# A change to a kernel

A Trainium2 kernel in raw Bass. Each change is traced through the code before it is run; then its result is given, and at the end why.

## The inputs

From the reference program:

~~~python
D_MODEL = 1024
BATCH = 1
SEQ = 1024
DEPTH = 1
DEC_BATCH = 8
DEC_SEQ = 1
PAST_LEN = 8192
PAGE_SIZE = 128
MIX_WIDTH = D_MODEL
SB_WIDTH = MIX_WIDTH // 2
SSM_WIDTH = MIX_WIDTH - SB_WIDTH
SB_HEAD_DIM = 64
SB_HEADS = SB_WIDTH // SB_HEAD_DIM
SB_BIAS_INIT = -8.0
SSM_GROUP = 16
SSM_GROUPS = SSM_WIDTH // SSM_GROUP
SSM_STATE = 64
D_FF = 2816
N_MEM = 256
X_HEADS = 4
X_HEAD_DIM = D_MODEL // X_HEADS
Q_BLOCK = 128
EPS = 1e-6
DT_MIN = 0.001
DT_MAX = 0.1
A_RE_CLIP = -1e-4
kernel_name = 'hymba_stickbreak_s5_macaron_step'
F32 = jnp.float32
~~~

The reference program's inputs, by name, type and shape:

~~~text
x_prompt: float32 [1, 1024, 1024]
x_sample: float32 [8, 1, 1024]
cache_k: float32 [1, 640, 128, 8, 64]
cache_v: float32 [1, 640, 128, 8, 64]
state_ssm_re: float32 [1, 8, 32, 64]
state_ssm_im: float32 [1, 8, 32, 64]
cache_mem_k: float32 [1, 8, 256, 4, 256]
cache_mem_v: float32 [1, 8, 256, 4, 256]
page_table: int32 [8, 64]
mem_prompt: float32 [1, 256, 1024]
g_ffn1: float32 [1, 1024]
w_ffn1_gate: float32 [1, 1024, 2816]
w_ffn1_up: float32 [1, 1024, 2816]
w_ffn1_down: float32 [1, 2816, 1024]
g_mix: float32 [1, 1024]
w_in: float32 [1, 1024, 2048]
sb_bias: float32 [1, 8]
ssm_a_re: float32 [1, 32, 64]
ssm_a_im: float32 [1, 32, 64]
ssm_log_dt: float32 [1, 32]
ssm_b_re: float32 [1, 32, 64, 16]
ssm_b_im: float32 [1, 32, 64, 16]
ssm_c_re: float32 [1, 32, 16, 64]
ssm_c_im: float32 [1, 32, 16, 64]
ssm_d: float32 [1, 512]
w_glu: float32 [1, 512, 512]
b_glu: float32 [1, 512]
g_sb_out: float32 [1, 512]
g_ssm_out: float32 [1, 512]
w_out: float32 [1, 1024, 1024]
g_xattn: float32 [1, 1024]
g_mem: float32 [1, 1024]
w_xq: float32 [1, 1024, 1024]
w_xk: float32 [1, 1024, 1024]
w_xv: float32 [1, 1024, 1024]
w_xo: float32 [1, 1024, 1024]
g_ffn2: float32 [1, 1024]
w_ffn2_gate: float32 [1, 1024, 2816]
w_ffn2_up: float32 [1, 1024, 2816]
w_ffn2_down: float32 [1, 2816, 1024]
g_final: float32 [1024]
~~~

## The kernel

This version passes the check below. Parts that the changes do not touch are left out, as marked.

~~~python
import math
from contextlib import ExitStack
import concourse.bass as bass
from concourse import mybir
from concourse.alu_op_type import AluOpType as ALU
F32 = mybir.dt.float32
F32R = mybir.dt.float32r
I32 = mybir.dt.int32
ACT = mybir.ActivationFunctionType
AX = mybir.AxisListType
ds = bass.ds
P = 128
# ... lines 13 to 15 left out
NS = 8
NT = NP + NS
D = 1024
# ... lines 19 to 26 left out
class Stream:
    def __init__(self, k, name, width=D):
        self.k, self.width = k, width
        self.landed = [k.sem(f"{name}_landed{r}") for r in range(RAW_RING)]
        self.hi_done = k.sem(f"{name}_hi_done")
        self.lo_done = k.sem(f"{name}_lo_done")
    def credits_dve(self, dve):
        dve.sem_inc(self.lo_done, RAW_RING)
    def load(self, eng, n, c, src, shape=None):
        eng.wait_ge(self.lo_done, n + 1)
        dst = self.k.raw[:, c % RAW_RING, 0:self.width]
        if shape:
            dst = dst.rearrange("p (k m) -> p k m", k=shape)
        eng.dma_start(dst, src).then_inc(self.landed[c % RAW_RING], 16)
# ... lines 41 to 66 left out
class Norm:
    def __init__(self, k, name, tiles, src, blocks, gain, hi, lo, square, tmp, root, aux, banks, first=None):
        self.first = first or (lambda t: 0)
        self.k, self.tiles, self.src, self.blocks, self.gain = k, tiles, src, blocks, gain
        self.hi, self.lo, self.square, self.tmp, self.root, self.aux, self.banks = hi, lo, square, tmp, root, aux, banks
        self.squared, self.summed, self.rooted, self.inverse, self.scaled, self.hi_done, self.lo_done = (
            k.sem(f"{name}_{s}") for s in ("squared", "summed", "rooted", "inverse", "scaled", "hi_done", "lo_done"))
# ... lines 74 to 143 left out
class Late:
    def __init__(self, k, name, tiles, src, gain, hi, lo, square, acc, root, mean, banks):
        self.k, self.tiles, self.src, self.gain = k, tiles, src, gain
        self.hi_, self.lo_, self.square_, self.acc, self.root, self.mean_, self.banks = hi, lo, square, acc, root, mean, banks
        self.hi_done, self.lo_done, self.squared, self.added, self.summed, self.averaged, self.rooted, self.inverse = (
            k.sem(f"{name}_{s}") for s in ("hi_done", "lo_done", "squared", "added", "summed", "averaged", "rooted", "inverse"))
# ... lines 150 to 152 left out
    def count(self):
# ... lines 154 to 207 left out
class Project:
    def __init__(self, k, name, count, src, hi, lo, tiles, banks, blocks=KD, late=None):
        self.k, self.count, self.src, self.hi_, self.lo_, self.late = k, count, src, hi, lo, late
        self.tiles, self.banks, self.blocks = tiles, banks, blocks
        self.w = Stream(k, name, blocks * P)
        self.summed = k.sem(f"{name}_summed")
        self.drained = k.sem(f"{name}_drained")
        assert 6 * len(tiles) % len(banks) == 0 and (count < 12 or count % 6 >= 3)
# ... lines 216 to 227 left out
    def credits_drain(self, eng):
        eng.sem_inc(self.drained, len(self.banks))
    def act(self, act, drain=None, ahead=True):
        T = len(self.tiles)
# ... lines 232 to 271 left out
        T = len(self.tiles)
# ... lines 273 to 285 left out
        T = len(self.tiles)
# ... lines 287 to 301 left out
        self.units(pe, step)
# ... lines 303 to 312 stand in the diff
    def chunks(self, t):
        span = NS * self.PERIOD
        return range(min(t, span) * NS * self.CHUNKS // span, min(t + 1, span) * NS * self.CHUNKS // span)
    def sample(self, t, after):
        b, rest = divmod(t - after + 1, self.PERIOD)
# ... lines 318 to 334 stand in the diff
        self.values = a["cache_v"].rearrange("g p n -> p g n")
        self.kt = k.at(f"{name}_kt", [P, self.KR, self.KC * 512])
        self.vt = k.at(f"{name}_vt", [P, self.VR, 512])
        self.q = k.at(f"{name}_q", [P, 512])
        self.z = k.at(f"{name}_z", [P, 512])
        self.zb = k.at(f"{name}_zb", [P, 512])
        self.e = k.at(f"{name}_e", [P, 512])
        self.w = k.at(f"{name}_w", [P, 512])
        self.mask = k.at(f"{name}_mask", [P, 512])
        self.own = k.at(f"{name}_own", [P, 512])
        self.later_sb = self.own
        self.tri = k.at(f"{name}_tri", [P, P])
        self.bias = k.at(f"{name}_bias", [P, NS])
        self.pages = k.at(f"{name}_pages", [1, NS * self.PAGES], I32)
        self.tables_in = k.sem(f"{name}_tables_in")
        self.consts = k.sem(f"{name}_consts")
        self.q_in = k.sem(f"{name}_q_in")
        self.k_in = [k.sem(f"{name}_k_in{r}") for r in range(self.KR)]
# ... lines 353 to 358 stand in the diff
        self.sums = k.sem(f"{name}_sums")
        self.later = k.sem(f"{name}_later")
        self.within = k.sem(f"{name}_within")
        self.logw = k.sem(f"{name}_logw")
        self.weighted = k.sem(f"{name}_w_done")
        self.v_used = k.sem(f"{name}_v_used")
        self.own_done = k.sem(f"{name}_own_done")
        self.columns_done = k.sem(f"{name}_columns")
        self.stored = k.sem(f"{name}_stored")
    def load_tables(self, sp):
        sp.dma_start(self.pages[:, :], self.k.a["page_table"].rearrange("b g -> (b g)").rearrange("(a n) -> a n", a=1)).then_inc(self.tables_in, 16)
        sp.dma_start(self.bias[:, :], self.k.a["sb_bias"].rearrange("(a n) -> a n", a=1).to_broadcast([P, NS])).then_inc(self.tables_in, 16)
        sp.wait_ge(self.tables_in, 32)
# ... lines 372 to 378 stand in the diff
            sp.dma_start(self.q[:, :], self.k.qs_dram[b:b + 1, :].to_broadcast([P, 512])).then_inc(self.q_in, 16)
        for j in range(self.KC):
            at = b * self.PAGES + c * self.KC + j
            page = sp.value_load(self.pages[0:1, at:at + 1], min_val=0, max_val=639)
            sp.dma_start(self.kt[:, n % self.KR, j * 512:(j + 1) * 512], self.keys[:, ds(page, 1), :]).then_inc(self.k_in[n % self.KR], 16)
    def prepare(self, pool):
        pool.memset(self.tri[:, :], 1.0).then_inc(self.consts, 1)
        pool.memset(self.mask[:, :], 1.0).then_inc(self.consts, 1)
        pool.wait_ge(self.consts, 2)
        pool.affine_select(out=self.tri[:, :], in_=self.tri[:, :], compare_op=ALU.is_ge, fill=0.0, base=0,
                           pattern=[[-1, P]], channel_multiplier=1).then_inc(self.consts, 1)
        for c in range(4):
            rows = self.mask[32 * c:32 * c + 32, :]
            pool.wait_ge(self.consts, 3 + 2 * c)
            pool.affine_select(out=rows, in_=rows, compare_op=ALU.is_ge, fill=0.0, base=512 * c,
                               pattern=[[1, 512]], channel_multiplier=-64).then_inc(self.consts, 1)
            pool.wait_ge(self.consts, 4 + 2 * c)
            pool.affine_select(out=rows, in_=rows, compare_op=ALU.is_ge, fill=0.0, base=63 - 512 * c,
                               pattern=[[-1, 512]], channel_multiplier=64).then_inc(self.consts, 1)
        pool.wait_ge(self.consts, 11)
        pool.wait_ge(self.tables_in, 32)
    def load_v(self, pool, n):
        if n >= self.VR:
            pool.wait_ge(self.v_used, n // 4 - self.VR // 4 + 1)
        page = pool.value_load(self.pages[0:1, n:n + 1], min_val=0, max_val=639)
        pool.dma_start(self.vt[:, n % self.VR], self.values[:, ds(page, 1), :]).then_inc(self.v_in[n % self.VR], 16)
    def score(self, v, n):
# ... lines 406 to 413 left out
        v.wait_ge(self.k_in[r], (n // self.KR + 1) * 32)
        v.tensor_tensor(keys, keys, q, ALU.mult).then_inc(self.k_times_q, 1)
    def score_heads(self, v, n):
        c, r = n % 32, n % self.KR
# ... lines 418 to 425 stand in the diff
        v.scalar_tensor_tensor(out=view(self.zb), in0=view(self.z), scalar=0.125,
                               in1=self.bias[:, :].rearrange("p (a h) -> p a h", a=1).to_broadcast([P, self.PAGES, NS]),
                               op0=ALU.mult, op1=ALU.add).then_inc(self.biased, 1)
    def softplus(self, v, b):
        v.wait_ge(self.kept, b * 3 + 3)
        v.scalar_tensor_tensor(out=self.e[:, :], in0=self.zb[:, :], scalar=0.0, in1=self.e[:, :], op0=ALU.max,
                               op1=ALU.add).then_inc(self.softplus_done, 1)
# ... lines 433 to 439 stand in the diff
            v.tensor_tensor_scan(self.later_sb[:, last - 8 + h::-8], self.k.ones[:, 0:self.PAGES - 1],
                                 self.k.ps[7][:, last + h:8 + h - 1:-8] if h else self.k.ps[7][:, last:7:-8],
# ... lines 442 to 448 left out
    def own_heads(self, v, b):
        v.wait_ge(self.v_used, (b + 1) * 16)
        v.wait_ge(self.logw, 2 * min(b + 2, NS))
        if b == 0:
            v.wait_ge(self.consts, 11)
        v.tensor_tensor(self.own[:, :], self.k.ps[6][:, :], self.mask[:, :], ALU.mult).then_inc(self.own_done, 1)
    def log_keep(self, act, b):
# ... lines 456 to 459 left out
        act.activation(self.e[:, :], self.zb[:, :], ACT.Abs).then_inc(self.kept, 1)
        act.wait_ge(self.kept, b * 3 + 1)
        act.activation(self.e[:, :], self.e[:, :], ACT.Exp, scale=-1.0).then_inc(self.kept, 1)
        act.wait_ge(self.kept, b * 3 + 2)
# ... lines 464 to 472 stand in the diff
                       ACT.Copy).then_inc(self.stored, 1)
    def page_sums(self, pe, b):
# ... lines 475 to 477 left out
        pe.matmul(self.k.ps[7][:, :], self.k.ones[:, :], self.e[:, :], start=True, stop=True).then_inc(self.sums, 1)
    def within_page(self, pe, b):
        if b == 0:
            pe.wait_ge(self.consts, 11)
        pe.wait_ge(self.later, b * 9 + 9)
        pe.matmul(self.k.ps[7][:, :], self.tri[:, :], self.e[:, :], start=True, stop=True).then_inc(self.within, 1)
    def weigh(self, pe, n):
        b, quad = divmod(n, 16)
        if quad == 0:
            pe.wait_ge(self.weighted, b + 1)
            if b:
                pe.wait_ge(self.stored, b)
        for c in range(4):
            p = n * 4 + c
            pe.wait_ge(self.v_in[p % self.VR], (p // self.VR + 1) * 16)
            i = pe.matmul(self.k.ps[6][32 * c:32 * c + 32, :], self.w[:, quad * 32:(quad + 1) * 32], self.vt[:, p % self.VR],
                          start=quad == 0, stop=quad == 15)
        i.then_inc(self.v_used, 1)
    def columns(self, pe, b):
        pe.wait_ge(self.own_done, b + 1)
        for j in range(4):
# ... lines 499 to 504 stand in the diff
        self.ctx = ExitStack()
        self.cursor = (nc.sbuf_base + 31) // 32 * 32
        self.persistent()
    def sem(self, name):
        return self.nc.alloc_semaphore(name=name)
    def at(self, name, shape, dt=F32):
# ... lines 511 to 516 left out
    def persistent(self):
# ... lines 518 to 525 left out
        self.ones = self.at("ones", [P, P])
        self.gains = self.at("gains", [P, 7, KD])
        self.b_glu = self.at("b_glu", [P, 4])
        self.osT = self.at("osT", [P, 4, NS])
        self.psum = self.ctx.enter_context(nc.psum_tensor("banks", [P, 8 * 512], F32))
        self.ps = [self.psum[:, b * 512:(b + 1) * 512] for b in range(8)]
        self.arena = self.cursor
        self.ssm_angle, self.ssm_ck, self.ssm_gt, self.ssm_rot, self.ssm_states = 13, 60, 66, 210, 28
        scratch = lambda name, shape: nc.dram_tensor(name, shape, F32).ap()
        self.ck_dram = [scratch(f"ck{i}_scratch", [P, 16 * 9 * 16]) for i in range(2)]
        self.gm_dram = [scratch(f"gm{i}_scratch", [P, 2048]) for i in range(2)]
        self.rot_dram = [scratch(f"rot{i}_scratch", [P, 2048]) for i in range(2)]
        self.kg_dram = scratch("kg_scratch", [16, 32 * P])
        self.smalls_dram = scratch("smalls_scratch", [P, 560])
# ... lines 540 to 545 stand in the diff
        T, L, C, G = 16, 8, 16, 32
        SAMPLES = KD * NS
# ... lines 548 to 575 left out
        rows = place("a_rows", [P, 4, P], 62)
# ... lines 577 to 607 left out
        at = {item: n for n, item in enumerate(order)}
# ... lines 609 to 621 left out
        with nc.Block() as block:
            @block.sync
            def _(sp):
                sp.dma_start(xs[:, :], a["x_sample"]).then_inc(q["x_in"], 16)
                for n in range(len(units)):
                    if n >= RING:
                        sp.wait_ge(q["used"], n - RING + 1)
# ... lines 629 to 640 left out
            def _(pool):
                pool.memset(self.ones[:, :], 1.0).then_inc(q["consts"], 1)
                pool.memset(self.ident[:, :], 0.0).then_inc(q["consts"], 1)
                pool.wait_ge(q["consts"], 2)
                pool.affine_select(out=self.ident[:, :], in_=self.ident[:, :], compare_op=ALU.not_equal,
                                   fill=1.0, base=0, pattern=[[-1, P]], channel_multiplier=1).then_inc(q["consts"], 1)
# ... lines 647 to 677 left out
            def _(act):
# ... lines 679 to 703 left out
                def squares(tb):
                    act.wait_ge(xp_in[tb % 4], 16 * (tb // 4 + 1))
                    for h in range(2):
# ... lines 707 to 709 left out
                        act.activation(unused[:, :], xp[:, tb % 4, h * 512:(h + 1) * 512], ACT.Square,
                                       accum_out=ss[:, tb, h:h + 1]).then_inc(q["p_squared"], 1)
# ... lines 712 to 774 left out
            def _(v):
# ... lines 776 to 940 left out
                def normed(t):
                    part = slice(t * 512, (t + 1) * 512)
# ... lines 943 to 964 left out
            def _(pe):
# ... lines 966 to 1039 left out
                for n in range(NFF):
# ... lines 1041 to 1047 left out
                    i.then_inc(q["used"], 1)
# ... lines 1049 to 1075 left out
                for c in range(8):
# ... lines 1077 to 1083 left out
                    i.then_inc(q["used"], 1)
# ... lines 1085 to 1087 left out
    def ffn1(self):
        nc, a, ps = self.nc, self.a, self.ps
        self.cursor = self.arena
        name, tiles, gate, up, down = "ffn", PROMPT_TILES, a["w_ffn1_gate"], a["w_ffn1_up"], a["w_ffn1_down"]
        T, N, GROUPS, DOWNS, DR = 2, NP, FF // 256, 2 * KD, 2
        plan = Timetable()
# ... lines 1094 to 1122 left out
        with nc.Block() as block:
            @block.sync
            def _(sp):
                def load(n):
                    if n < GROUPS * 6:
                        src, parts = weight_unit(n)
                        w.load(sp, n, n % 6, src, parts)
# ... lines 1130 to 1134 left out
                for t in ticks:
                    for n in split_in(t):
                        load(n + RAW_RING)
                    for n in plan.chunks(t):
                        if n + d.KR < NS * plan.CHUNKS:
                            d.load_k(sp, n + d.KR)
            @block.gpsimd
            def _(pool):
# ... lines 1143 to 1149 stand in the diff
            @block.scalar
            def _(act):
# ... lines 1152 to 1154 left out
                def hi(n, free, used):
# ... lines 1156 to 1161 left out
                def g_hi_tile(i, f, t):
                    act.wait_ge(g_done, i * (2 * T) + (f * T + t + 1 + T))
                    act.wait_ge(down_ps, i * DOWNS + 1)
                    act.activation(ghi[:, f, t * 512:(t + 1) * 512], gt[:, t], ACT.Copy).then_inc(g_hi, 1)
                def beside(t):
                    if (b := plan.sample(t, plan.KEEP)) is not None:
# ... lines 1168 to 1174 stand in the diff
                    base = i * (2 * T)
                    if at == 0:
# ... lines 1177 to 1179 left out
                    elif at == 1:
# ... lines 1181 to 1191 left out
                    elif at == 6:
                        silu_tile(i, 1, 1)
                        hi(i * 6 + 5, gate_ps, base + 2 * T)
                    elif at == 7:
                        g_hi_tile(i, 1, 0)
                    elif at == 8:
# ... lines 1198 to 1205 stand in the diff
                v.sem_inc(g_done, T)
                v.sem_inc(g_lo, T)
# ... lines 1208 to 1215 left out
                def g_lo_tile(i, f, t):
                    v.wait_ge(g_hi, i * (2 * T) + (f * T + t + 1))
                    part = slice(t * 512, (t + 1) * 512)
                    v.tensor_tensor(glo[:, f, part], gt[:, t], ghi[:, f, part].bitcast(F32), ALU.subtract).then_inc(g_lo, 1)
                def beside(t):
                    if (b := plan.sample(t, plan.SOFT)) is not None:
                        d.softplus(v, b)
                    if (b := plan.sample(t, plan.LATER)) is not None:
# ... lines 1224 to 1230 stand in the diff
                    x = self.xT[:, k, tile * 512:(tile + 1) * 512]
                    v.wait_ge(down_ps, i * DOWNS + (m + 2))
                    v.scalar_tensor_tensor(out=x, in0=ps[DOWN[m % DR]], scalar=0.5, in1=x, op0=ALU.mult,
                                           op1=ALU.add).then_inc(drained, 1)
                for t in ticks:
                    i, at = divmod(t, plan.PER_GROUP)
                    chunks = iter(plan.chunks(t))
                    tiles_down = iter(range(4 * (at - 8), 4 * (at - 7)) if at >= 8 else ())
                    def drain_next():
                        m = next(tiles_down, None)
                        if m is not None:
                            drain(i, m)
                    def score_next():
                        n = next(chunks, None)
# ... lines 1245 to 1251 stand in the diff
                    elif at in (7, 8):
                        g_tile(i, 1, at - 7)
# ... lines 1254 to 1270 left out
            def _(pe):
                pe.sem_inc(down_ps, 1)
                def unit_tile(i, c, t):
# ... lines 1274 to 1278 left out
                    for k in range(KD):
                        last = three_passes(pe, ps[bank], self.whi[c % 3][:, k * P:(k + 1) * P],
                                            self.wlo[c % 3][:, k * P:(k + 1) * P], hhi[:, k, t * 512:(t + 1) * 512],
                                            hlo[:, k, t * 512:(t + 1) * 512], k == 0, k == KD - 1)
                    last.then_inc(up_ps if is_up else gate_ps, 1)
# ... lines 1284 to 1295 left out
                    j.then_inc(down_ps, 1)
# ... lines 1297 to 1303 stand in the diff
                    if (b := plan.sample(t, plan.TRI)) is not None:
                        d.within_page(pe, b)
                for t in ticks:
                    i, at = divmod(t, plan.PER_GROUP)
# ... lines 1308 to 1315 left out
    def ffn(self, name, tiles, gate, up, down, gain):
        nc, a, ps = self.nc, self.a, self.ps
        self.cursor = self.arena
        T = len(tiles)
# ... lines 1320 to 1361 left out
        with nc.Block() as block:
# ... lines 1363 to 1484 left out
            def _(pe):
                pe.sem_inc(down_ps, 1)
                def unit(i, c):
                    f, is_up = divmod(c, 2)
                    w.ready(pe, i * 6 + c)
                    for t, (t0, n) in enumerate(tiles):
                        pe.wait_ge(up_r if is_up else gate_r, i * (2 * T) + (f * T + t + 1))
                        bank = (UP if is_up else GATE)[t]
                        for k in range(KD):
                            if isinstance(i, int) and i == 0 and c == 0:
                                late.operand(pe, t, k)
                            last = three_passes(pe, ps[bank][:, 0:n], self.whi[c % 3][:, k * P:(k + 1) * P],
# ... lines 1497 to 1550 left out
    def attention(self):
        nc, a, o, ps = self.nc, self.a, self.o, self.ps
# ... lines 1553 to 1570 left out
        S = {n: self.sem(f"at_{n}") for n in names}
        stores = [self.sem(f"at_stores{r}") for r in range(2)]
        def chunks(s):
            n = (s % BLOCKS + 1) * P
            return [(n0, min(n, n0 + HALF)) for n0 in range(0, n, HALF)]
# ... lines 1576 to 1588 left out
        with nc.Block() as block:
# ... lines 1590 to 1599 left out
            def _(pool):
                pool.memset(hide[:, :], 0.0).then_inc(S["consts"], 1)
                pool.wait_ge(S["consts"], 1)
                pool.affine_select(out=hide[:, :], in_=hide[:, :], compare_op=ALU.is_gt, fill=MASKED, base=0,
                                   pattern=[[-1, P]], channel_multiplier=1).then_inc(S["consts"], 1)
                pool.memset(keep[:, :, :, EDGE:EDGE + 4], 1.0).then_inc(S["edges"], 1)
            @block.scalar
            def _(act):
# ... lines 1608 to 1628 left out
                def take(item):
                    n = number[item]
                    act.wait_ge(S["turned"], n + 1)
                    if item[0] == "rows":
# ... lines 1633 to 1637 left out
                        rows = (ktm, vtm)[which]
# ... lines 1639 to 1664 left out
            def _(v):
                v.wait_ge(S["edges"], 1)
                for s in range(STEPS):
                    t, n = s % SLOTS, chunks(s)[-1][1]
                    m = first_chunk[s + 1]
                    for h in range(2):
                        v.wait_ge(S["kept"], 2 * m - 1 + h)
                        back = keep[:, t, h, NP - 1:(NP - n - 1 if n < NP else None):-1]
                        v.tensor_tensor_scan(back, back, back, 1.0, ALU.mult, ALU.min).then_inc(S["scanned"], 1)
                    for h in range(2):
                        v.wait_ge(S["chance"], 2 * m - 1 + h)
                        v.wait_ge(S["scanned"], 2 * s + h + 1)
                        v.tensor_tensor(w[:, t, h, 0:n], w[:, t, h, 0:n], keep[:, t, h, NP - n + 1:NP + 1],
                                        ALU.mult).then_inc(S["weighted"], 1)
            @block.tensor
            def _(pe):
                def scores(s, c):
# ... lines 1682 to 1684 left out
                    last = n1 == (qb + 1) * P
                    if m >= 2:
                        pe.wait_ge(S["chance"], 2 * (m - 1))
                    for h in range(2):
                        rows = slice(h * 64, h * 64 + 64)
# ... lines 1690 to 1696 left out
                def turn(item):
                    n = number[item]
                    if n >= 2:
# ... lines 1700 to 1702 left out
                        else:
                            pe.wait_ge(S["taken"], sum(x[0] == "turn" for x in items[:n - 1]))
# ... lines 1705 to 1709 left out
                    else:
                        _, s, h, c = item
                        n0, n1 = chunks(s)[c]
                        pe.wait_ge(S["weighted"], 2 * s + h + 1)
# ... lines 1714 to 1717 left out
                def values(s):
# ... lines 1719 to 1723 left out
                    pe.wait_ge(S["taken"], sum(x[0] == "turn" for x in items[:number[of_step(s)[-1]] + 1]))
# ... lines 1725 to 1730 left out
                pe.wait_ge(S["consts"], 4)
# ... lines 1732 to 1744 left out
    def ssm(self):
        nc, a, o, ps = self.nc, self.a, self.o, self.ps
        T, L, C, G = 16, 8, 16, 32
        XW, SW = P + 40, P + 1
        place = self.place
# ... lines 1750 to 1760 left out
        pw = smalls[:, 0:288].rearrange("p (i k t) -> p i k t", i=2, k=L + 1)
        m8 = smalls[:, 288:304]
# ... lines 1763 to 1775 stand in the diff
                 "split_lo", "gated")
        q = {n: self.sem(f"s_{n}") for n in names}
        groups_of = lambda i: slice(i // 2 * 8 + i % 2, i // 2 * 8 + 8, 2)
        quads, kinds = 0, {}
        for kind, n in (("U", 8), ("X", 11), ("gsum", 16), ("final", 1), ("y", 8), ("ysample", 8), ("turn", 9)):
            kinds[kind] = quads
            quads += n
# ... lines 1783 to 1788 stand in the diff
                for i in range(2):
                    sp.dma_start(gm[i][:, :, :].rearrange("p t n -> p (t n)"), self.gm_dram[i]).then_inc(q["gm_in"], 16)
# ... lines 1791 to 1794 left out
                    sp.dma_start(ck[i][:, :, :, :].rearrange("p t k c -> p (t k c)"), self.ck_dram[i]).then_inc(q["ck_in"], 16)
                sp.wait_ge(q["cleared"], 2)
# ... lines 1797 to 1802 stand in the diff
                for j, dst in enumerate(("ssm_re_sample", "ssm_im_sample")):
                    sp.dma_start(o[dst].rearrange("b (t x) -> (b t) x", x=P), srows[:, 2 + j]).then_inc(q["ystores"], 16)
                sp.wait_ge(q["taken"], kinds["turn"])
                glu.sp(sp)
                sp.wait_ge(q["ystores"], 64)
            @block.gpsimd
# ... lines 1809 to 1814 stand in the diff
                def take(kind, i, out, in_, func=ACT.Copy, last=True, **kw):
                    act.wait_ge(q["quad"], kinds[kind] + i + 1)
                    ins = act.activation(out, in_, func, **kw)
                    if last:
# ... lines 1819 to 1826 left out
                for i in range(16):
# ... lines 1828 to 1830 left out
                    take("gsum", i, gsm[:, :, i], b[:, :, XW - NS:XW])
                take("final", 0, srows[0:T, 0:2].rearrange("p i x -> p (i x)"), bank("final", 0)[0:T, 0:2 * P], last=False)
                take("final", 0, srows[:, 2:4].rearrange("p i x -> p (i x)"), bank("final", 0)[:, 2 * P:4 * P])
                for i in range(8):
                    take("y", i, yg[:, :, :].rearrange("p l (g c) -> p g l c", c=C)[:, groups_of(i)],
                         bank("y", i).rearrange("p (g l c) -> p g l c", g=4, l=L), ACT.Gelu_apprx_tanh)
# ... lines 1837 to 1842 stand in the diff
                act.wait_ge(q["taken"], kinds["turn"] + 9)
                act.wait_ge(q["ystores"], 64)
                act.activation(ghi[:, :, :], gT[:, :, :], ACT.Copy).then_inc(q["split_hi"], 1)
# ... lines 1846 to 1854 left out
            def _(v):
# ... lines 1856 to 1878 left out
                v.wait_ge(q["taken"], kinds["gsum"] + 16)
# ... lines 1880 to 1900 left out
                    tt(sn[:, i], sn[:, i], gsm[:, i].rearrange("p t b -> p b t"), ALU.add)
# ... lines 1902 to 1907 stand in the diff
                def gated(n, c, tt_, t0, size, bank_):
# ... lines 1909 to 1914 left out
            def _(pe):
                def quad(kind, i):
# ... lines 1917 to 1920 left out
                def done(ins):
                    ins.then_inc(q["quad"], 1)
# ... lines 1923 to 1928 left out
                pe.wait_ge(q["taken"], kinds["X"])
# ... lines 1930 to 1937 left out
                pe.wait_ge(q["taken"], kinds["gsum"])
                pe.wait_ge(q["gm_in"], 32)
                for t_ in range(T):
                    b = quad("gsum", t_)
                    for j in range(2):
# ... lines 1943 to 1948 stand in the diff
                    turn(b[0:T, i * P:(i + 1) * P], sn[:, 2 + i, 0], self.ident[:, :])
# ... lines 1950 to 1954 left out
                for kind in ("y", "ysample"):
                    for i in range(8):
                        b = quad(kind, i)
                        for m in range(4):
# ... lines 1959 to 1968 left out
                            mm(out, x, toep[:, g, 0:steps * C], start=True, stop=False)
# ... lines 1970 to 1975 stand in the diff
                    for m in range(4):
                        ins = turn(b[:, m * P:(m + 1) * P], yg[:, l, m * P:(m + 1) * P], self.ident[:, :])
                    done(ins)
                b = quad("turn", 8)
# ... lines 1980 to 1982 left out
                pe.wait_ge(q["taken"], kinds["turn"] + 9)
                pe.wait_ge(q["split_lo"], 1)
                glu.pe(pe)
    def place(self, name, shape, kb, dt=F32, ring=False):
        off = (self.ring_start if ring else self.arena) + int(kb * 1024) // 32 * 32
        size = 4
        for n in shape[1:]:
            size *= n
        assert off + size <= (self.ring_end if ring else self.nc.sbuf_usable_end), name
        return self.nc.alloc_sbuf_tensor_at(name, shape, dt, offset=off)
    def memory(self):
        nc, a, o, ps = self.nc, self.a, self.o, self.ps
        NM = 256
        place = self.place
        rows = place("m_rows", [P, 2, D], 0)
# ... lines 1998 to 2013 left out
        with nc.Block() as block:
            @block.sync
            def _(sp):
                sp.dma_start(rows[:, :, :], a["mem_prompt"].rearrange("(b p) n -> p b n", p=P)).then_inc(rows_in, 16)
# ... lines 2018 to 2023 left out
            def _(act):
                proj.credits_drain(act)
                proj.act_ahead(act)
                for i in range(4):
                    act.wait_ge(mT_ps, i + 1)
                    act.activation(mT[:, 2 * i:2 * i + 2].rearrange("p k n -> p (k n)"), ps[4 + i], ACT.Copy).then_inc(mT_sb, 1)
                act.wait_ge(mT_sb, 4)
                norm.act(act)
                def drain(n, c, t, t0, size, bank):
                    dst = (self.mkT, mvT)[c % 2]
                    act.activation(dst[:, ds(proj.half, 1), :], ps[bank][:, 0:size].rearrange("p (a n) -> p a n", a=1),
                                   ACT.Copy).then_inc(proj.drained, 1)
                proj.act(act, drain, ahead=False)
                for i in range(8):
                    act.wait_ge(turned, i + 1)
                    j, b, half = i // 4, i // 2 % 2, i % 2
                    act.activation((mk, self.mv)[j][:, b, half * 512:(half + 1) * 512], ps[4 + i % 4], ACT.Copy).then_inc(out_sb, 1)
# ... lines 2041 to 2101 left out
        place = self.place
# ... lines 2103 to 2117 left out
        nc, a, place = self.nc, self.a, self.place
# ... lines 2119 to 2147 left out
    def cross(self):
        nc, a, ps, place = self.nc, self.a, self.ps, self.place
# ... lines 2150 to 2162 left out
        mask = place("c_mask", [32, D], 137.5)
# ... lines 2164 to 2170 left out
        with nc.Block() as block:
            @block.sync
            def _(sp):
                def load(n):
                    if n >= 4:
                        if n - 4 < NS:
                            sp.wait_ge(q["reduced"], n - 3)
                        else:
                            sp.wait_ge(q["v_used"], n - 4 - NS + 1)
                    src = a["cache_mem_k" if n < NS else "cache_mem_v"][n % NS].rearrange("(b p) n -> p b n", p=P)
                    sp.dma_start(cache[:, n % 4], src).then_inc(cache_in[n % 4], 16)
# ... lines 2182 to 2194 left out
            def _(pool):
# ... lines 2196 to 2199 left out
                pool.affine_select(out=m3, in_=m3, compare_op=ALU.is_ge, fill=0.0, base=0, pattern=[[-8, HEADS], [0, NM]],
                                   channel_multiplier=1).then_inc(q["consts"], 1)
                pool.wait_ge(q["consts"], 3)
                pool.affine_select(out=m3, in_=m3, compare_op=ALU.is_ge, fill=0.0, base=7, pattern=[[8, HEADS], [0, NM]],
                                   channel_multiplier=-1).then_inc(q["consts"], 1)
# ... lines 2205 to 2211 left out
            def _(act):
# ... lines 2213 to 2236 left out
                act.activation(sp_[:, :], ps[0][0:32, 0:NM], ACT.Exp, bias=smx[:, 0:1], scale=SCALE,
                               accum_out=smx[:, 1:2]).then_inc(q["s_exp"], 1)
# ... lines 2239 to 2242 left out
                v.tensor_reduce(sel[:, :], self.ident[0:32, 0:32].rearrange("p (h b) -> p b h", b=NS), AX.X, ALU.add).then_inc(q["kept"], 1)
# ... lines 2244 to 2278 left out
                v.tensor_tensor(masked[:, :], self.psum[0:32, 1024:2048], mask[:, :], ALU.mult).then_inc(q["kept"], 1)
# ... lines 2280 to 2338 left out
        nc, o, ps, place = self.nc, self.o, self.ps, self.place
# ... lines 2340 to 2344 left out
        rows = place("y_rows", [P, 4, D], 50)
# ... lines 2346 to 2348 left out
        stored = [self.sem(f"y_stored{r}") for r in range(4)]
        count = lambda b: P if b < 8 else NS
# ... lines 2351 to 2425 left out
    for name, shape, _ in _OUTS:
# ... lines 2427 to 2430 left out
~~~

## The check

Each version is built for the chip and then run in the instruction-level simulator with its race detector on. The run must end, and the outputs must be finite and agree with the reference within bounds. A version can fail by a data race, a semaphore race, a deadlock, NaN or inf, wrong values, a read of memory that it has not written, or a refusal by the build. The simulator fills memory that was never written with NaN and refuses most reads of bytes that still belong to an earlier tile.

## Change 1, to the kernel above

~~~diff
--- before.py
+++ after.py
@@ -303,10 +303,11 @@
 class Timetable:
     PER_GROUP = 12
     TICKS = 132
-    PERIOD = 14
+    PERIOD = 15
     CHUNKS = 32
     QUADS = 16
-    V_TICKS = 12
+    V_TICKS = 13
+    WEIGHED_HERE = 6
     KEEP, SOFT, SUMS, LATER, TRI, LOGW, WEIGH, VALUES = range(1, 9)
     OWN = COLUMNS = VALUES + V_TICKS
     STORE = OWN + 1
@@ -318,17 +319,27 @@
         return b - 1 if rest == 0 and 1 <= b <= NS else None
     def quads(self, t):
         b, at = divmod(t - self.VALUES - (self.PERIOD - 1), self.PERIOD)
-        if not (0 <= b < NS and at < self.V_TICKS):
+        if not (0 <= b < self.WEIGHED_HERE and at < self.V_TICKS):
             return range(0)
         return range(b * self.QUADS + at * self.QUADS // self.V_TICKS,
                      b * self.QUADS + (at + 1) * self.QUADS // self.V_TICKS)
+    def weighed(self, t, after):
+        b = self.sample(t, after)
+        return None if b is None or b >= self.WEIGHED_HERE else b
     def quads_before(self, t):
         return sum(len(self.quads(x)) for x in range(t))
 class Decode:
     PAGES = 64
     KC = 2
-    KR = 4
+    KR = 5
     VR = 8
+    @staticmethod
+    def on_act(n):
+        return n % 3 == 2
+    def sums_before(self, n, on_act):
+        return sum(self.on_act(m) == on_act for m in range(n))
+    def wait_scored(self, eng, n):
+        eng.wait_ge(self.scored_act if self.on_act(n) else self.scored, self.sums_before(n + 1, self.on_act(n)))
     def __init__(self, k, name):
         self.k, a = k, k.a
         self.keys = a["cache_k"].rearrange("g p n -> p g n")
@@ -353,6 +364,7 @@
         self.v_in = [k.sem(f"{name}_v_in{r}") for r in range(self.VR)]
         self.k_times_q = k.sem(f"{name}_k_times_q")
         self.scored = k.sem(f"{name}_scored")
+        self.scored_act = k.sem(f"{name}_scored_act")
         self.biased = k.sem(f"{name}_biased")
         self.kept = k.sem(f"{name}_kept")
         self.softplus_done = k.sem(f"{name}_softplus")
@@ -372,7 +384,7 @@
     def load_k(self, sp, n):
         b, c = divmod(n, 32)
         if n >= self.KR:
-            sp.wait_ge(self.scored, n - self.KR + 1)
+            self.wait_scored(sp, n - self.KR)
         if c == 0:
             if b:
                 sp.wait_ge(self.k_times_q, n)
@@ -418,8 +430,16 @@
         v.wait_ge(self.k_times_q, n + 1)
         v.tensor_reduce(self.z[:, c * 16:(c + 1) * 16], self.kt[:, r].rearrange("p (h d) -> p h d", d=64), AX.X,
                         ALU.add).then_inc(self.scored, 1)
+    def score_heads_act(self, act, n):
+        c, r = n % 32, n % self.KR
+        act.wait_ge(self.k_times_q, n + 1)
+        for h in range(16):
+            part = self.kt[:, r, h * 64:(h + 1) * 64]
+            i = act.activation(part, part, ACT.Copy, accum_out=self.z[:, c * 16 + h:c * 16 + h + 1])
+        i.then_inc(self.scored_act, 1)
     def add_bias(self, v, b):
-        v.wait_ge(self.scored, b * 32 + 32)
+        for last in (b * 32 + 29, b * 32 + 30, b * 32 + 31):
+            self.wait_scored(v, last)
         if b:
             v.wait_ge(self.weighted, b)
         view = lambda t: t[:, :].rearrange("p (g h) -> p g h", h=NS)
@@ -433,7 +453,7 @@
     def later_pages(self, v, b):
         v.wait_ge(self.sums, b + 1)
         if b >= 2:
-            v.wait_ge(self.columns_done, b - 1)
+            v.wait_ge(self.columns_done, min(b - 1, Timetable.WEIGHED_HERE))
         last = 8 * (self.PAGES - 1)
         v.memset(self.later_sb[:, last:], 0.0).then_inc(self.later, 1)
         for h in range(NS):
@@ -464,9 +484,15 @@
         act.activation(self.e[:, :], self.e[:, :], ACT.Ln, bias=1.0).then_inc(self.kept, 1)
     def weights(self, act, b):
         act.wait_ge(self.logw, b * 2 + 2)
-        if b:
+        kept = b - Timetable.WEIGHED_HERE
+        if kept > 0:
+            act.wait_ge(self.k.weights_kept, 16 * kept)
+        elif b:
             act.wait_ge(self.v_used, b * 16)
         act.activation(self.w[:, :], self.zb[:, :], ACT.Exp).then_inc(self.weighted, 1)
+        if kept >= 0:
+            act.wait_ge(self.weighted, b + 1)
+            act.dma_start(self.k.ws_dram[kept], self.w[:, :]).then_inc(self.k.weights_kept, 16)
     def store(self, act, b):
         act.wait_ge(self.columns_done, b + 1)
         act.activation(self.k.osT[:, :, b:b + 1], self.k.ps[6][:, 0:4].rearrange("p (k a) -> p k a", a=1),
@@ -499,6 +525,63 @@
             i = pe.matmul(self.k.ps[6][:, j:j + 1], self.own[:, j * P:(j + 1) * P], self.k.ones[:, 0:1],
                           start=True, stop=True)
         i.then_inc(self.columns_done, 1)
+class Values:
+    VR = 8
+    FIRST = Timetable.WEIGHED_HERE
+    COUNT = NS - FIRST
+    BANKS = (6, 7)
+    def __init__(self, k, vt, w, own, mask, pages):
+        self.k, self.vt, self.w, self.own, self.mask, self.pages = k, vt, w, own, mask, pages
+        self.values = k.a["cache_v"].rearrange("g p n -> p g n")
+        self.pages_in, self.weights_in, self.consts, self.v_used, self.own_done, self.columns_done, self.stored = (
+            k.sem(f"late_v_{s}") for s in ("pages_in", "weights_in", "consts", "used", "own_done", "columns", "stored"))
+        self.v_in = [k.sem(f"late_v_in{r}") for r in range(self.VR)]
+    def load_pages(self, sp):
+        sp.dma_start(self.pages[:, :], self.k.a["page_table"][self.FIRST:NS].rearrange("b g -> (b g)").rearrange("(a n) -> a n", a=1)).then_inc(self.pages_in, 16)
+    def load_weights(self, sp):
+        sp.wait_ge(self.k.weights_kept, 16 * self.COUNT)
+        for b in range(self.COUNT):
+            sp.dma_start(self.w[:, b], self.k.ws_dram[b]).then_inc(self.weights_in, 16)
+    def prepare(self, pool):
+        pool.memset(self.mask[:, :], 1.0).then_inc(self.consts, 1)
+        for c in range(4):
+            rows = self.mask[32 * c:32 * c + 32, :]
+            pool.wait_ge(self.consts, 1 + 2 * c)
+            pool.affine_select(out=rows, in_=rows, compare_op=ALU.is_ge, fill=0.0, base=512 * c,
+                               pattern=[[1, 512]], channel_multiplier=-64).then_inc(self.consts, 1)
+            pool.wait_ge(self.consts, 2 + 2 * c)
+            pool.affine_select(out=rows, in_=rows, compare_op=ALU.is_ge, fill=0.0, base=63 - 512 * c,
+                               pattern=[[-1, 512]], channel_multiplier=64).then_inc(self.consts, 1)
+        pool.wait_ge(self.pages_in, 16)
+    def load(self, pool, n):
+        if n >= self.VR:
+            pool.wait_ge(self.v_used, n // 4 - self.VR // 4 + 1)
+        page = pool.value_load(self.pages[0:1, n:n + 1], min_val=0, max_val=639)
+        pool.dma_start(self.vt[:, n % self.VR], self.values[:, ds(page, 1), :]).then_inc(self.v_in[n % self.VR], 16)
+    def weigh(self, pe, n):
+        b, quad = divmod(n, 16)
+        if n == 0:
+            pe.wait_ge(self.weights_in, 16 * self.COUNT)
+        for c in range(4):
+            p = n * 4 + c
+            pe.wait_ge(self.v_in[p % self.VR], (p // self.VR + 1) * 16)
+            i = pe.matmul(self.k.ps[self.BANKS[b]][32 * c:32 * c + 32, :], self.w[:, b, quad * 32:(quad + 1) * 32],
+                          self.vt[:, p % self.VR], start=quad == 0, stop=quad == 15)
+        i.then_inc(self.v_used, 1)
+    def own_heads(self, v, b):
+        v.wait_ge(self.consts, 9)
+        v.wait_ge(self.v_used, (b + 1) * 16)
+        v.tensor_tensor(self.own[:, b], self.k.ps[self.BANKS[b]], self.mask[:, :], ALU.mult).then_inc(self.own_done, 1)
+    def columns(self, pe, b):
+        pe.wait_ge(self.own_done, b + 1)
+        for j in range(4):
+            i = pe.matmul(self.k.ps[self.BANKS[b]][:, j:j + 1], self.own[:, b, j * P:(j + 1) * P], self.k.ones[:, 0:1],
+                          start=True, stop=True)
+        i.then_inc(self.columns_done, 1)
+    def store(self, act, b):
+        act.wait_ge(self.columns_done, b + 1)
+        act.activation(self.k.osT[:, :, self.FIRST + b:self.FIRST + b + 1],
+                       self.k.ps[self.BANKS[b]][:, 0:4].rearrange("p (k a) -> p k a", a=1), ACT.Copy).then_inc(self.stored, 1)
 class Kernel:
     def __init__(self, nc, a, o):
         self.nc, self.a, self.o = nc, a, o
@@ -540,6 +623,8 @@
         self.qs_dram = nc.dram_tensor("qs_scratch", [NS, 512], F32).ap()
         self.xq_dram = nc.dram_tensor("xq_scratch", [NS, D], F32).ap()
         self.us_dram = nc.dram_tensor("us_scratch", [NS, 512], F32).ap()
+        self.ws_dram = [scratch(f"ws{b}_scratch", [P, 512]) for b in range(NS - Timetable.WEIGHED_HERE)]
+        self.weights_kept = self.sem("weights_kept")
     def samples_ahead(self):
         nc, a, o, ps, place = self.nc, self.a, self.o, self.ps, self.place
         CH, RING, NFF, FB = 256, 5, FF // 256, FF // P
@@ -1143,7 +1228,7 @@
                 d.prepare(pool)
                 begun = 0
                 for t in ticks:
-                    until = min(4 * plan.quads_before(t) + d.VR, NS * d.PAGES)
+                    until = min(4 * plan.quads_before(t) + d.VR, plan.WEIGHED_HERE * d.PAGES)
                     for n in range(begun, until if t >= plan.PERIOD + 2 else 0):
                         d.load_v(pool, n)
                         begun = n + 1
@@ -1168,7 +1253,7 @@
                         d.log_keep(act, b)
                     if (b := plan.sample(t, plan.WEIGH)) is not None:
                         d.weights(act, b)
-                    if (b := plan.sample(t, plan.STORE)) is not None:
+                    if (b := plan.weighed(t, plan.STORE)) is not None:
                         d.store(act, b)
                 for t in ticks:
                     i, at = divmod(t, plan.PER_GROUP)
@@ -1198,8 +1283,12 @@
                         hi(i * 6 + 6, up_ps, base + 2 * T)
                         g_hi_tile(i, 1, 1)
                     beside(t)
+                    for n in plan.chunks(t):
+                        if d.on_act(n):
+                            d.score_heads_act(act, n)
                 for t in range(plan.TICKS, plan.TICKS + plan.PERIOD):
                     beside(t)
+                act.wait_ge(self.weights_kept, 16 * (NS - plan.WEIGHED_HERE))
             @block.vector
             def _(v):
                 w.credits_dve(v)
@@ -1224,7 +1313,7 @@
                         d.later_pages(v, b)
                     if (b := plan.sample(t, plan.LOGW)) is not None:
                         d.log_weights(v, b)
-                    if (b := plan.sample(t, plan.OWN)) is not None:
+                    if (b := plan.weighed(t, plan.OWN)) is not None:
                         d.own_heads(v, b)
                 def drain(i, m):
                     tile, k = divmod(m, KD)
@@ -1245,7 +1334,8 @@
                         if n is not None:
                             d.score(v, n)
                             drain_next()
-                            d.score_heads(v, n)
+                            if not d.on_act(n):
+                                d.score_heads(v, n)
                             drain_next()
                     if at in (3, 4):
                         g_tile(i, 0, at - 3)
@@ -1297,7 +1387,7 @@
                 def beside(t):
                     for n in plan.quads(t):
                         d.weigh(pe, n)
-                    if (b := plan.sample(t, plan.COLUMNS)) is not None:
+                    if (b := plan.weighed(t, plan.COLUMNS)) is not None:
                         d.columns(pe, b)
                     if (b := plan.sample(t, plan.SUMS)) is not None:
                         d.page_sums(pe, b)
@@ -1763,13 +1853,16 @@
         s0 = smalls[:, 304:560].rearrange("p (i b t) -> p i b t", i=2, b=NS)
         X = place("s_X", [P, G, XW], 0, ring=True)
         t = [place(f"s_t{i}", [P, T * P], at) for i, at in enumerate((16, 24, 48, 56))]
-        S = [place("s_S0", [P, T, SW], 33), place("s_S1", [P, T, SW], 22, ring=True)]
+        S = [place("s_S0", [P, T, SW], 33), place("s_S1", [P, T, SW], 21, ring=True)]
         yg = place("s_yg", [P, L, 512], 0)
         gT = place("s_gT", [P, 4, NT], 16)
         ghi = place("s_ghi", [P, 4, NT], 33, F32R)
         glo = place("s_glo", [P, 4, NT], 81, F32R)
         self.ossm = place("ossm", [P, 4, NT], 125.5)
         sig = place("s_sig", [P, 2, 344], 50)
+        late_v = Values(self, place("s_vt", [P, Values.VR, 512], 99), place("s_vw", [P, Values.COUNT, 512], 41.25),
+                        place("s_vown", [P, Values.COUNT, 512], 56), place("s_vmask", [P, 512], 29.25, ring=True),
+                        place("s_vpages", [1, Values.COUNT * 64], 80.125, I32))
         glu = Project(self, "glu", 4, lambda n, c, half: a["w_glu"].rearrange("(k p) n -> p k n", p=P)[:, :, n * P:(n + 1) * P],
                       ghi, glo, ALL_TILES, [0, 1, 2, 3, 4, 5], blocks=4)
         names = ("gm_in", "rot_in", "ck_in", "smalls_in", "u_in", "toep_in", "cleared", "quad", "taken", "v", "ystores", "split_hi",
@@ -1783,6 +1876,7 @@
         with nc.Block() as block:
             @block.sync
             def _(sp):
+                late_v.load_pages(sp)
                 sp.wait_ge(q["cleared"], 1)
                 sp.dma_start(Us[0:NS, :, 0], self.us_dram.rearrange("b (g c) -> b g c", c=C)).then_inc(q["u_in"], 16)
                 sp.dma_start(Us[32:32 + NS, :, L - 1], self.us_dram.rearrange("b (g c) -> b g c", c=C)).then_inc(q["u_in"], 16)
@@ -1797,6 +1891,8 @@
                 taps = self.kg_dram.rearrange("c (g n) -> c g n", g=G)
                 for l in range(L):
                     sp.dma_start(toep[l * C:(l + 1) * C, :, l * C:P], taps[:, :, 0:(L - l) * C]).then_inc(q["toep_in"], 16)
+                sp.wait_ge(q["quad"], kinds["gsum"])
+                late_v.load_weights(sp)
                 sp.wait_ge(q["taken"], kinds["final"] + 1)
                 for j, dst in enumerate(("ssm_re_prompt", "ssm_im_prompt")):
                     sp.dma_start(o[dst].rearrange("g p -> (g p)").rearrange("(r x) -> r x", x=P), srows[0:T, j]).then_inc(q["ystores"], 16)
@@ -1809,6 +1905,10 @@
             def _(pool):
                 pool.memset(Us[:, :, :], 0.0).then_inc(q["cleared"], 1)
                 pool.memset(toep[:, :, :], 0.0).then_inc(q["cleared"], 1)
+                late_v.prepare(pool)
+                pool.wait_ge(q["quad"], kinds["final"])
+                for n in range(Values.COUNT * 64):
+                    late_v.load(pool, n)
             @block.scalar
             def _(act):
                 glu.credits_drain(act)
@@ -1837,6 +1937,8 @@
                 for i in range(8):
                     take("ysample", i, ys[:, :].rearrange("p (g c) -> p g c", c=C)[:, groups_of(i)],
                          bank("ysample", i)[0:NS].rearrange("p (g n) -> p g n", g=4)[:, :, 0:C], ACT.Gelu_apprx_tanh)
+                for b in range(Values.COUNT):
+                    late_v.store(act, b)
                 for i in range(8):
                     take("turn", i, gT[:, :, i:NP:L], bank("turn", i).rearrange("p (k n) -> p k n", k=4))
                 take("turn", 8, gT[:, :, NP:NT], bank("turn", 8)[:, 0:4 * NS].rearrange("p (k n) -> p k n", k=4))
@@ -1902,6 +2004,8 @@
                 for i in range(2):
                     step(v.tensor_copy(sn[:, 2 + i, 0], S[i][:, :, P:P + 1].rearrange("p t a -> p (t a)")))
                 assert n_v[0] == self.ssm_states, n_v[0]
+                for b in range(Values.COUNT):
+                    late_v.own_heads(v, b)
                 v.wait_ge(q["split_hi"], 1)
                 v.tensor_tensor(glo[:, :, :], gT[:, :, :], ghi[:, :, :].bitcast(F32), ALU.subtract).then_inc(q["split_lo"], 1)
                 glu.dve_ahead(v)
@@ -1943,6 +2047,13 @@
                         for e in range(2):
                             ins = mm(b[e * 64:e * 64 + 64, j * XW:(j + 1) * XW], gm[j][:, t_, e * 64:e * 64 + 64], X[:, 2 * t_ + e], start=True, stop=True)
                     done(ins)
+                quads_of_values = iter(range(Values.COUNT * 16))
+                def weigh(count):
+                    for _ in range(count):
+                        n = next(quads_of_values, None)
+                        if n is not None:
+                            late_v.weigh(pe, n)
+                weigh(14)
                 pe.wait_ge(q["v"], self.ssm_states)
                 b = quad("final", 0)
                 for i in range(2):
@@ -1970,6 +2081,9 @@
                             for j in range(2):
                                 ins = mm(out, s[j], ck[j][r, t_, 1:steps + 1].rearrange("p k c -> p (k c)"), start=False, stop=j == 1)
                         done(ins)
+                        weigh(2)
+                for b in range(Values.COUNT):
+                    late_v.columns(pe, b)
                 pe.wait_ge(q["taken"], kinds["turn"])
                 for l in range(8):
                     b = quad("turn", l)
~~~

### Trace

1. Hunks in order.
- `Timetable`: `PERIOD` 15, `V_TICKS` 13, `WEIGHED_HERE` 6; `OWN = COLUMNS = 21`, `STORE = 22`.
- `quads` limited to samples 0..5; new `weighed`; `KR` 5; `on_act`, `wait_scored`.
- New semaphore `scored_act`; `load_k` waits through `wait_scored`.
- New `score_heads_act`: ScalarE writes `kt` in place and `z` through `accum_out`; `add_bias` waits on three chunks.
- `later_pages`: `columns_done` wait capped at 6.
- `weights`: samples 6, 7 stored to `ws_dram`, semaphore `weights_kept`.
- New class `Values`: banks 6, 7, seven semaphores plus eight `v_in`.
- `ffn1`: `load_v` bound 384, `weighed` for store/own/columns, ScalarE scoring, final wait for 32.
- `ssm`: `s_S1` moved to ring 21; five new placed buffers; calls on all five engines.

2. Timetable. `sample(t, after)` gives b at t = 15(b+1) + after − 1. `span` = 120, and `chunks(t)` spreads 256 chunks over ticks 0..119; sample b ends at tick 15b+14, and KEEP follows at 15b+15. WEIGH for b=7 is t=126, inside 132 ticks. `quads`: divmod(t−22, 15), so sample 0 runs ticks 22..34, and OWN for it is 15+20 = 35. Sample 5 runs 97..109, OWN 110, STORE 111. The Python `divmod` keeps `at` non-negative and `0 <= b` rejects early ticks.

3. Counts on `scored` and `scored_act`. `on_act` holds for n = 2, 5, ..., 254. `wait_scored(n)` waits for the number of same-kind chunks up to n: n=0 gives `scored` ≥ 1, n=2 `scored_act` ≥ 1, n=3 `scored` ≥ 3, n=255 `scored` ≥ 171. `load_k(5)` waits on chunk 0, the previous user of slot 0; `load_k(7)` waits `scored_act` ≥ 1, slot 2. `add_bias` for b=0 waits on 29 (ScalarE, 10), 30, 31 (`scored` 22). Three consecutive indices always hold the last ScalarE chunk and the last VectorE chunk. Each semaphore has one incrementing engine.

4. Does one increment cover 16 activations? `i.then_inc(self.scored_act, 1)` sits on h=15 only. The Trainium skill's page "PSUM — Partial Sum Buffer" states that the ScalarE queue is strict FIFO and that an engine-attached increment fires on completion; it claims completion order only for matmuls. The 16 activations touch disjoint 64-column parts of `kt` and disjoint columns of `z`, so no two conflict with each other. The ordering of h=0..14 against the refill of `kt` rests on that one increment and is not fully closed by a stated rule. Operands are SBUF fp32, and an accumulator output is a ScalarE feature.

5. Is `z` overwritten by ScalarE while `add_bias` of the previous sample still reads it? Chunk 32 (32 % 3 = 2) is a ScalarE chunk writing `z[:, 0:16]`. `score_heads_act` waits only on `k_times_q` ≥ 33, raised by `score(v, 32)`. Lines 406–413 of `score` and the call site of `add_bias` are left out, so the wait between them cannot be set down. A printed line bears on it: at tick 15 `beside(t)` precedes the scoring loop, and `log_keep(act, 0)` reads `zb`, the output of `add_bias`; chunk 32 = 15·256/120 is the first chunk of tick 15. Its waits, lines 456–459, are also left out, but any wait that makes the `zb` read sound puts `add_bias` complete before the ScalarE chunk is issued. The same alignment holds at ticks 30, ..., 105, since 15 ticks carry exactly 32 chunks.

6. A cycle between ScalarE and VectorE? ScalarE at the end of tick t needs `score(n)` of tick t. `score(n)` needs `k_in`, whose load waits on chunk n−5; a tick holds at most 3 chunks, so n−5 lies in an earlier tick. The load itself is issued at the tick of chunk n−5. `add_bias` needs ScalarE chunks of tick 14 or earlier, issued before `log_keep`. Within the tick, VectorE's `g_tile` and `drain` depend on ScalarE work placed before the scoring loop, or on earlier ticks, as far as printed. No cycle appears.

7. `later_sb` is `own`. `later_pages(7)` waits `columns_done` ≥ min(6, 6) = 6; b=6 waits for 5. At b=6 (tick 108), `columns(4)` at tick 95 is done, and `own_heads(5)` at tick 110 waits `logw` ≥ 14, so it overwrites `own` after `log_weights(6)` at tick 110, which stands before it in `beside`. The total of `columns_done` is 6, reachable.

8. `w` and `ws_dram`. `weights(6)`: kept = 0, waits `v_used` ≥ 96, the full count. It runs at tick 111, after the last quad at 109. It then waits `weighted` ≥ 7 before the DMA reads `w`. `weights(7)` waits `weights_kept` ≥ 16 before overwriting `w`; the second DMA is issued only after that, so the 16 comes from one DMA. The block ends on 32. `load_v` stops at 384 = 96 quads × 4.

9. Space in `ffn1`. `kt` grows by 1024 × 4 = 4096 bytes per partition; the total cannot be formed from the printed lines.

10. Placement in `ssm`. `s_S0` at 33 KiB: 16×129×4 = 8256 bytes, ending at 33792+8256 = 42048, below `s_vw` at 42240, which ends at 46336, below `t[2]` at 49152. In the ring, `X` takes 32×168×4 = 21504 = 21 KiB, so `s_S1` starts at its end and ends at 29760; `s_vmask` starts at 29952 and ends at 32000. `s_vown` 56..60 KiB aliases `t[3]`. `s_vw` aliases `ghi` (33 KiB + 16512 bytes = 50304). `ghi` is written after `taken` ≥ turn+9, and the turns follow every `weigh` and `columns` on TensorE, where matmuls complete in order. `own_heads` follows the scans on VectorE and waits `v_used` ≥ 16, reached after `pe.wait_ge(q["v"], self.ssm_states)`: only 14 quads precede that wait. `glo` spans 82944..99456, clear of `s_vt` at 101376 and `s_vpages` at 82048..82560. What lay at 41.25 and 99 KiB (lines 1750–1760) is left out; the new waits on `quad` ≥ gsum and ≥ final guard those writes.

11. Flow in `ssm`. GpSimd waits `quad` ≥ 35, met after the last gsum quad, just before `weigh(14)`. Quads: 14 + 16×2 ≥ 32, all issued by y-iteration 9. `load(8)` waits `v_used` ≥ 1; `load(127)` ≥ 30. `load_weights` waits only on `quad` ≥ 19 and a count of 32 already reached; the `weights_in` wait is for the full 32. `store` on ScalarE precedes the turn takes; `columns` precedes `taken` ≥ turn, and `own_heads` needs only `v_used` and `consts` = 1+8 = 9.

12. PSUM. Each column tile opens with `start=quad == 0` in its own quadrant; by the same page, groups in different quadrants of a bank are independent. `columns(0)` waits `own_done` ≥ 1 before writing bank 6, while `own_heads(1)` reads bank 7. Whether `bank(kind, i)` uses banks 6 or 7 is left out; `glu` lists 0..5 only. `osT` columns 6, 7 are now written in `ssm`; their reader is not printed.

13. No printed line yields a certain fault. The riskiest new access is the ScalarE write of `z` at chunk 32b, closed by `log_keep` standing before it in the same tick, together with `act.wait_ge(self.k_times_q, n + 1)`. Next in rank come the unseen aliases under `s_vw`, `s_vt` and banks 6, 7, then the extra 4 KiB. The forecast is a pass, with a data race the likeliest alternative.

Verdict before the run: it passes the check (chance of passing: 60 in 100).

### Result

The version passed the check. It also gave the right result on a Trainium2 chip.

## Why change 1 passed

A near version failed with a data race:

~~~text
RaceCondition: Single-core race (core 0)
WRITE(at_v_rows_24574) without proper synchronization with prior op READ(ffn_w_1787) that updates weights_kept to 32, but this WRITE only waited on weights_kept >= 16. The prior op is SDMA packets on HWDGE queue of Activation (qActDynamicHW) engines 0,1,2,3,4,5,6,7,8,9,10,11,12,13,14,15 (#11 on engine 0).
Prior Instruction I-17144 : ACT DMACopy wait:S[ffn_w_done]>=8 out=[dt.float32@ws1_scratch_set:[[512, 128], [1, 512]]] in=[dt.float32@ffn_w_1787_set:[[512, 128], [1, 512]]] queue=qActDynamicHW mode=Copy oob_is_err=True cce_op=AluOpType.bypass single_packet=False ant_dge_precooked=True  update:S[weights_kept]+=16
[cut]
~~~

From that version to this one:

~~~diff
--- before.py
+++ after.py
@@ -1289,4 +1289,5 @@
                 for t in range(plan.TICKS, plan.TICKS + plan.PERIOD):
                     beside(t)
+                act.wait_ge(self.weights_kept, 16 * (NS - plan.WEIGHED_HERE))
             @block.vector
             def _(v):
~~~

The weak place is the new DMA in `weights`: `act.dma_start(self.k.ws_dram[kept], self.w[:, :]).then_inc(self.k.weights_kept, 16)`. Samples 6 and 7 each issue one, so `weights_kept` ends at 32. The first is closed inside the loop, because `weights(7)` waits for 16 before it rewrites `w`. The second, issued at tick 126, has no later writer of `w` in `ffn1`, but the bytes of `w` are handed to a later phase.

The rule comes from the Trainium skill's page "DMA: Bandwidth & Descriptors": the ordering a kernel author has is the completion semaphore, once the full increment has arrived. Issuing the DMA does not by itself order a later compute write to the bytes that it reads. The line that supplies it is `act.wait_ge(self.weights_kept, 16 * (NS - plan.WEIGHED_HERE))`, a wait for 32 at the end of ScalarE's `ffn1` stream.

The near version lacks exactly this line. Its message names I-17144, the copy from `ffn_w` to `ws1_scratch` that raises `weights_kept` to 32, against a write to `at_v_rows` that had seen only 16, the count from `weights(7)`. The writer is likely ScalarE's `take` in `attention`; the message is cut there. The wait for 32 in `load_weights` stands in `ssm` on the sync queue and did not order that write. Before the change no DMA read `w`. The near version on a chip: not run.

The trace in hindsight. Step 8 held the deciding line, but only as "The block ends on 32"; it never asked which later phase reuses the bytes of `w`, and step 13 ranked another access first. Step 13 is false in "the ScalarE write of `z` at chunk 32b": only chunks 32, 128 and 224 go to ScalarE; 64, 96, 160 and 192 go to VectorE. Steps 5, 6, 9, 10 and 12 rested on left-out lines. The run settles, for the checker, the 4096 extra bytes, the `ssm` aliases, banks 6 and 7, and the single increment of step 4; the chip result is consistent with that but states no ordering rule.

To carry over. When a change adds a DMA that reads an SBUF buffer near the end of a block whose bytes a later phase reuses, check that the full completion count of the last such DMA is waited for before the first write to those bytes. A wait placed in the phase that consumes the stored data does not cover a phase that runs in between.
